# A change to a kernel

A Trainium2 kernel in raw Bass. Each change is traced through the code before it is run; then its result is given, and at the end why.

## The inputs

From the reference program:

~~~python
D_MODEL = 1024
BATCH = 1
SEQ = 1024
DEPTH = 1
CHUNK = 64
HEAD_DIM = 64
ATT_HEADS = (D_MODEL // 2) // HEAD_DIM
ATT_KV_HEADS = ATT_HEADS // 4
ATT_GROUP = ATT_HEADS // ATT_KV_HEADS
WINDOW = 128
WINDOW_CHUNKS = WINDOW // CHUNK
RWKV_HEADS = (D_MODEL // 2) // HEAD_DIM
ATT_WIDTH = ATT_HEADS * HEAD_DIM
KV_WIDTH = ATT_KV_HEADS * HEAD_DIM
RWKV_WIDTH = RWKV_HEADS * HEAD_DIM
MIX_WIDTH = ATT_WIDTH + RWKV_WIDTH
DECAY_LORA = 64
AAA_LORA = 64
GATE_LORA = 128
ATT_PROJ = ATT_WIDTH + 2 * KV_WIDTH
RWKV_PROJ = 3 * RWKV_WIDTH + DECAY_LORA + AAA_LORA + GATE_LORA
IN_PROJ = ATT_PROJ + RWKV_PROJ
ATT_SPLITS = [ATT_WIDTH, ATT_WIDTH + KV_WIDTH]
RWKV_SPLITS = [RWKV_WIDTH, 2 * RWKV_WIDTH, 3 * RWKV_WIDTH,
               3 * RWKV_WIDTH + DECAY_LORA, 3 * RWKV_WIDTH + DECAY_LORA + AAA_LORA]
D_FF = 2816
CONV_WIDTH = 3
NORM_EPS = 1e-6
GN_EPS = HEAD_DIM * 1e-5
kernel_name = "hymba_swa_sink_rwkv7_convglu_sandwich"
_drawn_inputs = setup_inputs
def setup_inputs(seed: int = 0) -> dict:
    key = jax.random.key(seed)
    ks = jax.random.split(key, 24)
    L = DEPTH
    nrm = lambda k, shape, scale: jax.random.normal(k, shape, jnp.float32) * scale
    gain = lambda k, n: 1.0 + nrm(k, (L, n), 0.02)
    return {
        "x": nrm(ks[0], (BATCH, SEQ, D_MODEL), 1.0),
        "norm_mix_pre": gain(ks[1], D_MODEL),
        "w_in": nrm(ks[2], (L, D_MODEL, IN_PROJ), D_MODEL ** -0.5),
        "attn_sinks": nrm(ks[3], (L, ATT_HEADS), 0.5),
        "rwkv_mu": jax.random.uniform(ks[4], (L, RWKV_PROJ), jnp.float32, 0.0, 1.0),
        "rwkv_w0": jax.random.uniform(ks[5], (L, RWKV_WIDTH), jnp.float32, -5.0, 1.0),
        "rwkv_w_w2": nrm(ks[6], (L, DECAY_LORA, RWKV_WIDTH), DECAY_LORA ** -0.5),
        "rwkv_a0": nrm(ks[7], (L, RWKV_WIDTH), 0.1),
        "rwkv_w_a2": nrm(ks[8], (L, AAA_LORA, RWKV_WIDTH), AAA_LORA ** -0.5),
        "rwkv_w_g2": nrm(ks[9], (L, GATE_LORA, RWKV_WIDTH), GATE_LORA ** -0.5),
        "rwkv_k_k": 0.85 + nrm(ks[10], (L, RWKV_WIDTH), 0.05),
        "rwkv_k_a": 1.0 + nrm(ks[11], (L, RWKV_WIDTH), 0.05),
        "rwkv_r_k": nrm(ks[12], (L, RWKV_HEADS, HEAD_DIM), 0.1),
        "rwkv_ln_w": gain(ks[13], RWKV_WIDTH),
        "rwkv_ln_b": nrm(ks[14], (L, RWKV_WIDTH), 0.01),
        "w_out": nrm(ks[15], (L, MIX_WIDTH, D_MODEL), MIX_WIDTH ** -0.5),
        "norm_mix_post": gain(ks[16], D_MODEL),
        "norm_ffn_pre": gain(ks[17], D_MODEL),
        "ffn_w_up": nrm(ks[18], (L, D_MODEL, 2 * D_FF), D_MODEL ** -0.5),
        "ffn_conv_w": nrm(ks[19], (L, CONV_WIDTH, 2 * D_FF), CONV_WIDTH ** -0.5),
        "ffn_conv_b": nrm(ks[20], (L, 2 * D_FF), 0.01),
        "ffn_w_down": nrm(ks[21], (L, D_FF, D_MODEL), D_FF ** -0.5),
        "norm_ffn_post": gain(ks[22], D_MODEL),
    }
def setup_inputs(seed=0):
    import zlib
    import numpy as np
    out = dict(_drawn_inputs(seed))
    spreads = {}
    factors = {'attn_sinks': 3.284,
     'rwkv_ln_w': 3.805,
     'rwkv_ln_b': 7.996,
     'norm_mix_post': 3.477,
     'norm_ffn_pre': 3.439,
     'ffn_conv_b': 6.858,
     'norm_ffn_post': 4.904}
    for name, (base, spread) in spreads.items():
        noise = np.random.default_rng([zlib.crc32(name.encode()), seed]).standard_normal(out[name].shape)
        drawn = base * np.exp(spread * noise) if base else spread * noise
        out[name] = __import__('jax').numpy.asarray(drawn.astype(out[name].dtype))
    for name, factor in factors.items():
        out[name] = (out[name] * factor).astype(out[name].dtype)
    return out
~~~

## The kernel

This version passes the check below. Parts that the changes do not touch are left out, as marked.

~~~python
from contextlib import ExitStack
import numpy as np
import concourse.bass as bass
from concourse import mybir
P = 128
D, SEQ, HALF, FF = 1024, 1024, 512, 2816
HALVES, NT = SEQ // HALF, HALF // P
KT = D // P
CH, HD, HEADS, NP = 64, 64, 8, 4
PJ = FF // P
WIN = 3 * CH
LEVELS = (1, 2, 4, 8, 16, 32)
RAWS, SPLITS = 4, 2
DECAY = float(np.exp(-0.5))
EPS, GN_EPS = 1e-6, HD * 1e-5
# ... lines 16 to 22 left out
class Steps:
# ... lines 24 to 26 left out
    def after(self, name, it=0):
        return self.base + self.names.index(name) + 1 + it * len(self.names)
    def end(self):
        return self.base + len(self.names) * self.times
    def step(self, name):
        assert self.names[self.at % len(self.names)] == name, (self.names[self.at % len(self.names)], name)
        self.at += 1
        return 1
# ... lines 35 to 37 left out
    vec = ["ms", "rstd", "xs0"] + [n for i in range(NT) for n in ([f"xs{i + 1}"] if i < 3 else []) + [f"lo{i}_0", f"lo{i}_1"]]
# ... lines 39 to 41 left out
def loop_steps(more, gated):
    g0, g1, g2 = gate_steps(gated)
    lv = [[f"Y{v}_0", f"Y{v}_1"] for v in range(7)]
    tt = [[f"TT{v}_0", f"TT{v}_1"] for v in range(7)]
# ... lines 46 to 58 left out
    vec = (["RT", "wend", "G0", "G1", "Y1_0", "TT1_0", "Y1_1", "TT1_1", "sb0", "sb1", "MKA0", "mx0", "mx1"]
           + lv[2] + ["sb2"] + tt[2] + ["mx2", "sb3", "mx3", "m", "nm", "sd", "MKA1"] + g0
           + lv[3] + ["MRB0"] + tt[3] + g1 + lv[4] + ["MRB1"] + tt[4] + lv[5] + ["MRK0"] + tt[5] + g2 + ["MRK1", "den", "rden"]
           + lv[6] + tt[6] + (["Lp"] if more else []) + ["bon", "Ha", "PV"]
           + (["AN", "BT", "KT", "Vst"] if more else []) + ["Hb"])
    pool = ["RK", "tab", "Wa"] + (["glw", "glb", "gbv", "gg"] if gated else []) + ["BV", "Wb"] + (["KP", "BP"] if more else [])
    return pe, act, vec, pool
def plan(sems):
    npe, nact, nvec = norm_steps()
    units = [f"u{u}" for u in range(20)]
# ... lines 69 to 71 left out
    phases = {
        "norm": (npe, nact + first, nvec, [], 1),
        "rkv": (units[:4], both, shift, units[:4], 3),
        "lora": (units[:4], both, shift[:8] + [f"kr{p}" for p in range(NP)], units[:4], 1),
        "q": (units[:4] + ["ss", "vt"] + [f"{k}{p}" for p in range(NP) for k in "wa"] + [f"bc{p}" for p in range(NP)],
              ["s0", "e0", "th", "sg", "s1", "e1", "sq0", "sq1", "e2", "sq2", "sq3", "e3", "root"]
# ... lines 78 to 80 left out
              units[:4] + ["zp"], 1),
        "prep": ([], ["E", "Ei", "Ep", "qs", "kw"], ["Lp", "AN", "BT", "KT", "Vst", "scan1", "scan2", "scan3"],
                 ["KP", "BP"], 1),
        "mix_first": (*loop_steps(True, False), 1),
        "mix": (*loop_steps(True, True), NT - 2),
        "mix_end": (*loop_steps(False, True), 1),
        "gate": (["gp"] + [f"tr_{n}" for n in TURNS],
                 ["gb", "hi_a0", "gsq", "hi_a1"] + first + ["groot"] + [f"hi_{n}" for n in TURNS[2:]],
# ... lines 89 to 98 stand in the diff
               units[:4], PJ // 2),
        "down0": (units[:11], [f"s{u}" for u in range(11)] + ["f0", "f1"], ["f2", "f3"], units[:11], 1),
        "down1": (units[:11], [f"s{u}" for u in range(9)] + ["f0", "f1"], ["f2", "f3"], units[:11], 1),
        "last": ([], [f"sq{i}" for i in range(NT)] + ["root"],
                 ["ms", "rstd"] + [f"{k}{i}" for i in range(NT) for k in ("m", "y")], [], 1),
    }
    base = dict(pe=0, act=0, vec=4, pool=3)
    s11 = phases["down0"][1]
    early = {"norm": ([], [], [], [], 1),
             "down0": (units[:5] + [n for i in range(NT) for n in [f"tr{i}_0", f"tr{i}_1", f"u{5 + i}"]] + units[9:11],
                       s11[:3] + ["sq0", "sq1", s11[3], "sq2", "sq3", s11[4], "root"]
                       + [n for i in range(NT) for n in (s11[5 + i], f"hi{i}_0", f"hi{i}_1")] + s11[9:],
                       nvec + ["f2", "f3"], units[:11], 1),
             "down1": (units[:11], s11, ["f2", "f3"], units[:11], 1)}
    halves = []
    for hf in range(HALVES):
        half = {}
        for name, row in phases.items():
            if name == "norm" and hf:
# ... lines 118 to 127 left out
def build(nc, a, out):
    with ExitStack() as ctx:
# ... lines 130 to 140 left out
        bank = [ctx.enter_context(nc.psum_tensor(f"bank{b}", [P, 512], F32)) for b in range(8)]
# ... lines 142 to 153 left out
        gain = sb("gain", [P, D])
        small = sb("small", [P, 64])
# ... lines 156 to 162 left out
        xhi = sb("xhi", [P, KT, HALF], F32R)
        xlo = sb("xlo", [P, KT, HALF], F32R)
# ... lines 165 to 187 left out
        sq = [sb(f"sq{p}", [P, HALF]) for p in range(NP)]
# ... lines 189 to 213 left out
        hres = sb("hres", [P, NT, D])
        fo_at = cursor[0]
        cr = [[sb(f"cr{n}{m}", [P, 2 + HALF]) for m in range(2)] for n in range(2)]
        cc = [[sb(f"cc{n}{m}", [P, HALF]) for m in range(2)] for n in range(2)]
        gl = sb("gl", [P, HALF])
        endF = cursor[0]
# ... lines 220 to 225 stand in the diff
        sems = {e: sem(f"{e}_steps") for e in ("pe", "act", "vec", "pool")}
        const_in, mix_in = sem("const_in"), sem("mix_in")
        w_in_ = [sem(f"w_raw{n}") for n in range(RAWS)]
        x_in, gain_in, h_in, y_out = sem("x_in"), sem("gain_in"), sem("h_in"), sem("y_out")
        halves, order = plan(sems)
        pe_steps, act_steps, vec_steps, pool_steps = (sems[n] for n in ("pe", "act", "vec", "pool"))
        def after(hf, phase, eng, name, it=0):
            return halves[hf][phase][eng].after(name, it)
# ... lines 234 to 243 left out
        class Pass:
            def __init__(self, hf, ph, it=0):
                self.steps, self.it = halves[hf][ph]["vec"], it
                self.step = self.steps.step
            def after(self, name):
                return self.steps.after(name, self.it)
        def begin(e, hf, phase, me):
            steps = halves[hf][phase]
            if hf or phase != "norm":
                e.wait_ge(pe_steps, steps["pe"].base)
                e.wait_ge(act_steps, steps["act"].base)
            e.wait_ge(vec_steps, steps["vec"].base)
            e.wait_ge(pool_steps, steps["pool"].base)
# ... lines 257 to 266 left out
        for hf in range(HALVES):
# ... lines 268 to 271 left out
        def landed(hf, ph, u, it=0):
# ... lines 273 to 303 left out
        def split_lo(e, hf, ph, u, it):
            e.wait_ge(act_steps, hi_done(hf, ph, u, it))
            e.tensor_tensor(wlo[u % SPLITS][:], raw[u % RAWS][:], whi[u % SPLITS][:].bitcast(F32),
                            ALU.subtract).then_inc(pool_steps, halves[hf][ph]["pool"].step(f"u{u}"))
        block = ctx.enter_context(nc.Block())
        @block.sync
        def _(e):
            for dst, src in ((par, "par"), (cst, "cst")):
                e.dma_start(dst[:], a[src]).then_inc(const_in, 16)
            def load(hf, ph, u, it, src, dst=None):
                used = slot_before(hf, ph, u, it, RAWS)
                if used:
                    e.wait_ge(pool_steps, after(used[0], used[1], "pool", f"u{used[2]}", used[3]))
# ... lines 317 to 322 left out
            def x_tiles(hf):
                for i in range(NT):
                    e.dma_start(xr[:, i, :], xrow[:, hf * NT + i, :]).then_inc(x_in, 16)
                e.dma_start(gain[:], a["g_mix_pre"]).then_inc(gain_in, 16)
# ... lines 327 to 331 left out
            for hf in range(HALVES):
# ... lines 333 to 338 left out
                before = halves[hf - 1]["last"] if hf else halves[hf]["norm"]
                e.wait_ge(pe_steps, before["pe"].end())
                e.wait_ge(act_steps, before["act"].end())
                e.wait_ge(vec_steps, before["vec"].end())
# ... lines 343 to 349 left out
                e.wait_ge(act_steps, after(hf, "mix_end", "act", "Y"))
                e.wait_ge(vec_steps, after(hf, "mix_end", "vec", "Hb"))
                e.wait_ge(sems["pe"], halves[hf]["mix_end"]["pe"].end())
                e.dma_start(gain[:], a["g_mix_post"]).then_inc(gain_in, 16)
                for u in range(8):
                    if u == 6:
# ... lines 356 to 371 stand in the diff
                for n in range(2):
                    for u in range(11):
                        if u == 5 and n == 0 and hf + 1 < HALVES:
                            e.wait_ge(vec_steps, halves[hf]["up"]["vec"].end())
                            e.wait_ge(act_steps, halves[hf]["up"]["act"].end())
                            x_tiles(hf + 1)
                        if u == 5 and n == 1:
                            e.wait_ge(vec_steps, halves[hf]["down0"]["vec"].end())
                            e.dma_start(gain[:], a["g_ffn_post"]).then_inc(gain_in, 16)
                        load(hf, f"down{n}", u, 0, wd[:, 2 * u:2 * u + 2, 512 * n:512 * n + 512], r2[u % RAWS])
                if hf + 1 < HALVES:
                    first_units(hf + 1)
                    e.wait_ge(pe_steps, halves[hf]["down1"]["pe"].end())
                for i in range(NT):
                    e.wait_ge(vec_steps, after(hf, "last", "vec", f"y{i}"))
                    e.dma_start(yrow[:, hf * NT + i, :], hres[:, i, :]).then_inc(y_out, 16)
            e.wait_ge(y_out, 16 * NT * HALVES)
        @block.tensor
        def _(e):
# ... lines 391 to 395 left out
            def norm_tile(hf, ph, i, src):
                e.wait_ge(vec_steps, after(hf, ph, "vec", f"xs{i}"))
                for b in range(2):
                    if i >= 2:
                        e.wait_ge(vec_steps, after(hf, ph, "vec", f"lo{i - 2}_{b}"))
                    turn(hf, ph, f"tr{i}_{b}", bank[2 * (i % 2) + b], [src[:, i, P * k:P * k + P] for k in range(4 * b, 4 * b + 4)])
            def columns(hf, ph, u, it, dst):
                e.wait_ge(pool_steps, after(hf, ph, "pool", f"u{u}", it))
                hi = whi[u % SPLITS][:].rearrange("p (k n) -> p k n", k=KT)
                lo = wlo[u % SPLITS][:].rearrange("p (k n) -> p k n", k=KT)
# ... lines 406 to 410 left out
            def rows(hf, ph, u, it, lhs_hi, lhs_lo, k0, banks, first_k, last_k):
                e.wait_ge(pool_steps, after(hf, ph, "pool", f"u{u}", it))
                hi = whi[u % SPLITS][:].rearrange("p (k n) -> p k n", k=2)
                lo = wlo[u % SPLITS][:].rearrange("p (k n) -> p k n", k=2)
# ... lines 415 to 422 left out
            def lora_tiles(hf):
                ph = "q"
                st = halves[hf][ph]["pe"]
                e.wait_ge(act_steps, after(hf, ph, "act", "sq3"))
                for p in range(NP):
                    m = e.matmul(bank[6][0:8, :], ones8[:, p, :], sq[p][:], start=p == 0, stop=p == NP - 1)
                m.then_inc(pe_steps, st.step("ss"))
# ... lines 430 to 627 left out
            for hf in range(HALVES):
                if hf == 0:
                    begin(e, hf, "norm", "pe")
                    for i in range(NT):
                        norm_tile(hf, "norm", i, xr)
                    e.wait_ge(vec_steps, after(hf, "norm", "vec", "lo3_1"))
                else:
                    e.wait_ge(vec_steps, after(hf - 1, "down0", "vec", "lo3_1"))
# ... lines 636 to 648 left out
                begin(e, hf, "mix_first", "pe")
# ... lines 650 to 653 left out
                begin(e, hf, "gate", "pe")
                st = halves[hf]["gate"]["pe"]
                e.matmul(bank[7][:], sg[:, P * (NT - 1):P * NT], wg2[:], start=True, stop=True).then_inc(pe_steps, st.step("gp"))
                for n, name in enumerate(TURNS):
                    i = n % NT
                    if n >= NT:
                        e.wait_ge(vec_steps, after(hf, "gate", "vec", f"lo_a{i}"))
                    if name == "y3":
                        e.wait_ge(pool_steps, after(hf, "gate", "pool", "gg"))
                    turn(hf, "gate", f"tr_{name}", bank[i], [(rows_y if n >= NT else rows_a)[:, i, P * k:P * k + P] for k in range(4)])
                begin(e, hf, "out", "pe")
# ... lines 665 to 673 stand in the diff
                        e.wait_ge(act_steps, after(hf, "up", "act", f"e{'gv'[u % 2]}{u // 2}", g - 1))
                        columns(hf, "up", u, g, bank[u])
                e.wait_ge(vec_steps, after(hf, "up", "vec", "lo1", PJ // 2 - 2))
                for n in range(2):
                    if n:
                        e.wait_ge(act_steps, after(hf, "down0", "act", "f1"))
                        e.wait_ge(vec_steps, after(hf, "down0", "vec", "f3"))
                    for u in range(11):
                        if u == 10 and n == 0:
                            e.wait_ge(vec_steps, after(hf, "up", "vec", "lo1", PJ // 2 - 1))
                        if n == 0 and hf + 1 < HALVES and 5 <= u < 9:
                            norm_tile(hf, "down0", u - 5, xr)
                        rows(hf, f"down{n}", u, 0, ghi, glo, 2 * u, bank[4:8], 0, PJ - 1)
        @block.scalar
        def _(e):
            e.wait_ge(const_in, 32)
            def square(hf, ph, i, src, junk=jk):
                if i:
                    e.wait_ge(act_steps, after(hf, ph, "act", f"sq{i - 1}"))
                e.activation(junk[:], src[:, i, :], ACT.Square, accum_out=small[:, i:i + 1]).then_inc(act_steps, halves[hf][ph]["act"].step(f"sq{i}"))
            def root(hf, ph):
                e.wait_ge(vec_steps, after(hf, ph, "vec", "ms"))
                e.activation(small[:, 8:12], small[:, 4:8], ACT.Sqrt).then_inc(act_steps, halves[hf][ph]["act"].step("root"))
            def columns_hi(hf, ph, i):
                for b in range(2):
                    e.wait_ge(pe_steps, after(hf, ph, "pe", f"tr{i}_{b}"))
                    e.activation(xhi[:, 4 * b:4 * b + 4, P * i:P * i + P],
                                 bank[2 * (i % 2) + b][:].rearrange("p (k n) -> p k n", k=4), ACT.Copy).then_inc(act_steps, halves[hf][ph]["act"].step(f"hi{i}_{b}"))
            def ready(hf, ph, t):
# ... lines 703 to 706 left out
                if ph != "prep":
                    e.wait_ge(vec_steps, after(hf, ph, "vec", "wend", it))
                    e.wait_ge(pool_steps, tile_counts(hf, ph, t - 1)[1]("pool", "BP"))
# ... lines 710 to 715 left out
            def mix_tile(hf, ph, t):
# ... lines 717 to 732 left out
                def ex(h):
                    act(f"ex{h}", pr[:, h, CH:2 * P], scb[:, h, :], ACT.Exp, bias=den8[:, 1, h:h + 1],
                        accum_out=den8[:, 3, h:h + 1])
# ... lines 736 to 738 left out
                e.wait_ge(pool_steps, last("pool", "BV"))
# ... lines 740 to 780 left out
            for hf in range(HALVES):
# ... lines 782 to 821 left out
                def squares(p):
                    k_p = rkv[:, 1, :, P * p:P * p + P]
                    e.activation(sq[p][:].rearrange("p (t n) -> p t n", t=NT), k_p, ACT.Square,
                                 scale=par[:, KK_ + p:KK_ + p + 1]).then_inc(act_steps, st.step(f"sq{p}"))
# ... lines 826 to 838 left out
                e.wait_ge(pe_steps, after(hf, "q", "pe", "ss"))
                e.activation(rn[:, 0, :], bank[6][0:8, :], ACT.Sqrt).then_inc(act_steps, st.step("root"))
                for p in range(NP):
                    for nm, dst_, off, b in (("w", sig, W0, 4), ("a", av, A0, 5)):
                        e.wait_ge(pe_steps, after(hf, "q", "pe", f"{nm}{p}"))
                        e.activation(dst_[:, :, P * p:P * p + P],
                                     bank[b][:].rearrange("p (t n) -> p t n", t=NT), ACT.Sigmoid,
                                     bias=par[:, off + p:off + p + 1]).then_inc(act_steps, st.step(f"{nm}_{p}"))
# ... lines 847 to 855 left out
                begin(e, hf, "gate", "act")
                st = halves[hf]["gate"]["act"]
                def hi(name):
                    n = TURNS.index(name)
                    b, i = n // NT, n % NT
                    e.wait_ge(pe_steps, after(hf, "gate", "pe", f"tr_{name}"))
                    e.activation(xhi[:, 4 * b:4 * b + 4, P * i:P * i + P],
                                 bank[i][:].rearrange("p (k n) -> p k n", k=4), ACT.Copy).then_inc(act_steps, st.step(f"hi_{name}"))
                e.wait_ge(pe_steps, after(hf, "gate", "pe", "gp"))
                e.activation(gb[:], bank[7][:], ACT.Copy).then_inc(act_steps, st.step("gb"))
                hi("a0")
                e.wait_ge(vec_steps, after(hf, "gate", "vec", "gyc"))
                e.activation(gsq[:], gyn[:], ACT.Square).then_inc(act_steps, st.step("gsq"))
                hi("a1")
                for u in range(2):
                    split_hi(e, hf, "out", u, 0, st, f"s{u}")
                e.wait_ge(vec_steps, after(hf, "gate", "vec", "gvar"))
                e.activation(den8[:, 7, :], den8[:, 6, :], ACT.Sqrt).then_inc(act_steps, st.step("groot"))
                for name in TURNS[2:]:
# ... lines 875 to 880 stand in the diff
                        split_hi(e, hf, "up", u - 6, 0, st, f"s{u}")
# ... lines 882 to 897 stand in the diff
                    for u in range(4):
                        n, m, k = u // 2, u % 2, "gv"[u % 2]
                        if u < 2:
                            split_hi(e, hf, "up", u + 2, g, st, f"s{u}")
                        elif last:
                            split_hi(e, hf, "down0", u - 2, 0, st, f"s{u}")
                        else:
                            split_hi(e, hf, "up", u - 2, g + 1, st, f"s{u}")
                        e.wait_ge(pe_steps, after(hf, "up", "pe", f"u{u}", g))
                        e.wait_ge(vec_steps, after(hf, "up", "vec", f"k{k}{n}", g - 1))
                        e.activation(cr[n][m][:, 2:2 + HALF], bank[u][:], ACT.Copy).then_inc(act_steps, st.step(f"e{k}{n}"))
                        if m:
                            e.wait_ge(vec_steps, after(hf, "up", "vec", f"0g{n}", g))
                            e.wait_ge(vec_steps, after(hf, "up", "vec", f"m{1 - n}", g if n else g - 1))
# ... lines 912 to 915 left out
                for n in range(2):
                    ph = f"down{n}"
                    st = halves[hf][ph]["act"]
                    for u in range(11):
# ... lines 920 to 925 left out
                        if n == 0 and hf + 1 < HALVES:
                            if u in (2, 3):
                                e.wait_ge(x_in, 16 * NT * (hf + 2))
                                e.wait_ge(pe_steps, halves[hf]["up"]["pe"].end())
                                square(hf, ph, 2 * u - 4, xr)
                                square(hf, ph, 2 * u - 3, xr)
                            elif u == NT:
                                root(hf, ph)
                            elif 0 <= u - NT - 1 < NT:
                                columns_hi(hf, ph, u - NT - 1)
# ... lines 936 to 938 left out
                begin(e, hf, "last", "act")
                for i in range(NT):
                    square(hf, "last", i, fo, fj)
                root(hf, "last")
        @block.vector
        def _(e):
            for n, cell in enumerate((shcar[:], cvcar[:], vA[:, 0, :], H[0][:])):
                e.memset(cell, 0.0).then_inc(sems["vec"], 1)
            e.wait_ge(const_in, 32)
            def rstd(v, hf, ph):
                e.wait_ge(act_steps, after(hf, ph, "act", "sq3"))
                e.tensor_scalar(small[:, 4:8], small[:, 0:4], 1.0 / D, EPS, ALU.mult, ALU.add).then_inc(vec_steps, v.step("ms"))
# ... lines 951 to 956 stand in the diff
                def scaled(i):
                    e.scalar_tensor_tensor(dst[:, i, :], src[:, i, :], small[:, 12 + i:13 + i], gain[:], ALU.mult, ALU.mult).then_inc(vec_steps, v.step(f"xs{i}"))
                scaled(0)
# ... lines 960 to 969 stand in the diff
                e.wait_ge(act_steps, copied)
                e.wait_ge(vec_steps, v.after(f"b{n}"))
                e.tensor_tensor(shd[:], s[:, 0:HALF], s[:, 1:1 + HALF], ALU.subtract).then_inc(vec_steps, v.step(f"d{n}"))
                e.wait_ge(vec_steps, v.after(f"d{n}"))
                x, y = shd[:], s[:, 1:1 + HALF]
                if four:
                    x, y = (z.rearrange("p (t n) -> p t n", t=NT) for z in (x, y))
                e.scalar_tensor_tensor(dst, x, mu, y, ALU.mult, ALU.add).then_inc(vec_steps, v.step(f"s{n}"))
                e.tensor_copy(car, s[:, HALF:HALF + 1]).then_inc(vec_steps, v.step(f"c{n}"))
            def ready(hf, ph, t, part=2):
                v = Pass(hf, ph, tile_pass(ph, t - 1))
                def tile(x):
                    return x[:, bass.ds(t, 1), :].rearrange("p a d -> p (a d)")
                if part != 1:
                    e.tensor_tensor(Lp[:], tile(L), tile(sig), ALU.subtract).then_inc(vec_steps, v.step("Lp"))
                if part != 0:
                    e.wait_ge(act_steps, after(hf, ph, "act", "Ep", v.it))
                    e.scalar_tensor_tensor(AN[:], tile(kk), -1.0, Ep[:], ALU.mult, ALU.mult).then_inc(vec_steps, v.step("AN"))
                    e.tensor_tensor(BT[:], tile(av), Ei[:], ALU.mult).then_inc(vec_steps, v.step("BT"))
                    e.tensor_tensor(KTl[:], tile(rkv[:, 1]), Ei[:], ALU.mult).then_inc(vec_steps, v.step("KT"))
                    e.tensor_copy(Vst[:], tile(rkv[:, 2])).then_inc(vec_steps, v.step("Vst"))
            def centre(v, t):
                rows = rows_y[:, bass.ds(t, 1), :].rearrange("p a (h n) -> p (a h) n", h=HEADS)
                e.tensor_reduce(den8[:, 8, :], rows, AX, ALU.add).then_inc(vec_steps, v.step("gsum"))
                e.wait_ge(vec_steps, v.after("gsum"))
                e.tensor_scalar(den8[:, 8, :], den8[:, 8, :], 1.0 / HD, None, ALU.mult).then_inc(vec_steps, v.step("gmean"))
                e.wait_ge(vec_steps, v.after("gmean"))
                e.tensor_tensor(gyn[:].rearrange("p (h n) -> p h n", h=HEADS), rows,
                                den8[:, 8, :].unsqueeze(2).to_broadcast([P, HEADS, HD]), ALU.subtract).then_inc(vec_steps, v.step("gyc"))
            def variance(v, squared):
                e.wait_ge(act_steps, squared)
                e.tensor_reduce(den8[:, 6, :], gsq[:].rearrange("p (h n) -> p h n", h=HEADS), AX, ALU.add).then_inc(vec_steps, v.step("gssq"))
                e.wait_ge(vec_steps, v.after("gssq"))
                e.tensor_scalar(den8[:, 6, :], den8[:, 6, :], 1.0 / HD, GN_EPS, ALU.mult, ALU.add).then_inc(vec_steps, v.step("gvar"))
            def scale(v, root):
                e.wait_ge(act_steps, root)
                e.reciprocal(den8[:, 8, :], den8[:, 7, :]).then_inc(vec_steps, v.step("grstd"))
                e.wait_ge(vec_steps, v.after("grstd"))
                g8 = gyn[:].rearrange("p (h n) -> p h n", h=HEADS)
                e.tensor_tensor(g8, g8, den8[:, 8, :].unsqueeze(2).to_broadcast([P, HEADS, HD]), ALU.mult).then_inc(vec_steps, v.step("gyn"))
            def mix_tile(hf, ph, t):
# ... lines 1011 to 1018 left out
                def masked(name, dst, odd, b, mask, src=None):
                    e.wait_ge(pe_steps, done("pe", name))
                    e.tensor_tensor(dst[:, odd], four(b[:]), over(mask), ALU.mult).then_inc(vec_steps, v.step(name))
                def scores(j):
                    h2 = slice(4 * (j % 2) + 2 * (j // 2), 4 * (j % 2) + 2 * (j // 2) + 2)
                    e.wait_ge(pe_steps, done("pe", f"sc{j}"))
                    e.tensor_tensor(scb[:, h2, :], bank[6 + j % 2][:, 0:2 * WIN].rearrange("p (a n) -> p a n", a=2), table[:, h2, :], ALU.add).then_inc(vec_steps, v.step(f"sb{j}"))
                def highest(j):
                    h2 = slice(4 * (j % 2) + 2 * (j // 2), 4 * (j % 2) + 2 * (j // 2) + 2)
                    e.wait_ge(vec_steps, v.after(f"sb{j}"))
                    e.tensor_reduce(den8[:, 0, h2], scb[:, h2, :], AX, ALU.max).then_inc(vec_steps, v.step(f"mx{j}"))
# ... lines 1030 to 1032 left out
                def TT(lv):
                    for odd in range(2):
                        e.wait_ge(pe_steps, done("pe", f"TT{lv}_{odd}"))
                        e.tensor_tensor(Tt[:, odd], four(bank[4 + odd][:]), Tt[:, odd], ALU.add).then_inc(vec_steps, v.step(f"TT{lv}_{odd}"))
                e.wait_ge(pe_steps, last("pe", "YU"))
                e.tensor_tensor(RT[:], tile(rkv[:, 0]), E[:], ALU.mult).then_inc(vec_steps, v.step("RT"))
                e.wait_ge(pool_steps, last("pool", "Wb"))
# ... lines 1040 to 1042 left out
                e.wait_ge(pool_steps, last("pool", "BV"))
                for odd in range(2):
                    masked(f"Y1_{odd}", Yb, odd, bank[4 + odd], level[0])
                    e.wait_ge(vec_steps, v.after(f"Y1_{odd}"))
                    e.tensor_tensor(Tt[:, odd], Yb[:, odd], over(ident), ALU.add).then_inc(vec_steps, v.step(f"TT1_{odd}"))
# ... lines 1048 to 1092 left out
                for c in range(2):
# ... lines 1094 to 1097 left out
                    e.tensor_tensor(H[1 - c][:], HW[:], b[:, 0:NP * HD].rearrange("p (a n) -> p a n", a=NP), ALU.add).then_inc(vec_steps, v.step("H" + nm))
                    if c == 0:
                        e.wait_ge(pe_steps, done("pe", "PV"))
                        e.wait_ge(vec_steps, v.after("rden"))
                        e.tensor_tensor(rows_a[:, bass.ds(t, 1), :].rearrange("p a (h n) -> p (a h) n", h=HEADS), bank[6][:].rearrange("p (h n) -> p h n", h=HEADS),
                                        den8[:, 0, :].unsqueeze(2).to_broadcast([P, HEADS, CH]), ALU.mult).then_inc(vec_steps, v.step("PV"))
                    if c == 0 and ph != "mix_end":
                        e.wait_ge(pool_steps, last("pool", "BP"))
                        ready(hf, ph, t + 1, 1)
            for hf in range(HALVES):
# ... lines 1108 to 1124 left out
                for p in range(NP):
                    e.tensor_scalar(kk[:, :, P * p:P * p + P], rkv[:, 1, :, P * p:P * p + P], par[:, KK_ + p:KK_ + p + 1], None, ALU.mult).then_inc(vec_steps, v.step(f"kr{p}"))
                v = Pass(hf, "q")
                e.wait_ge(act_steps, after(hf, "q", "act", "root"))
                e.tensor_scalar(rn[:, 1, :], rn[:, 0, :], 1e-12, None, ALU.max).then_inc(vec_steps, v.step("nmax"))
                e.wait_ge(vec_steps, v.after("nmax"))
                e.reciprocal(rn[:, 2, :], rn[:, 1, :]).then_inc(vec_steps, v.step("rn"))
                for p in range(NP):
# ... lines 1133 to 1138 left out
                    e.tensor_scalar(tmp, av[part], 1.0, par[:, KA + p:KA + p + 1], ALU.subtract, ALU.mult).then_inc(vec_steps, v.step(f"t{p}"))
                    e.wait_ge(vec_steps, v.after(f"t{p}"))
                    e.scalar_tensor_tensor(k_p, tmp, 1.0, k_p, ALU.add, ALU.mult).then_inc(vec_steps, v.step(f"k{p}"))
                def scan(v, t):
                    e.tensor_tensor_scan(L[:, t, :], chunks[:], sig[:, t, :], 0.0, ALU.mult, ALU.add).then_inc(vec_steps, v.step(f"scan{t}"))
                e.wait_ge(act_steps, after(hf, "q", "act", "w_3"))
                scan(v, 0)
                for p in range(NP):
                    part = (slice(None), slice(None), slice(P * p, P * p + P))
                    e.wait_ge(pe_steps, after(hf, "q", "pe", f"bc{p}"))
                    e.tensor_tensor(kk[part], kk[part], bank[p][:].rearrange("p (t n) -> p t n", t=NT), ALU.mult).then_inc(vec_steps, v.step(f"kn{p}"))
                    e.wait_ge(vec_steps, v.after(f"kn{p}"))
                    e.tensor_tensor(av[part], av[part], kk[part], ALU.mult).then_inc(vec_steps, v.step(f"b{p}"))
                begin(e, hf, "prep", "vec")
                ready(hf, "prep", 0)
                for t in range(1, NT):
                    scan(Pass(hf, "prep"), t)
                begin(e, hf, "mix_first", "vec")
# ... lines 1157 to 1160 left out
                begin(e, hf, "gate", "vec")
                v = Pass(hf, "gate")
                def lo(name):
                    n = TURNS.index(name)
                    b, i = n // NT, n % NT
                    e.wait_ge(act_steps, after(hf, "gate", "act", f"hi_{name}"))
                    cols = (slice(None), slice(4 * b, 4 * b + 4), slice(P * i, P * i + P))
                    e.tensor_tensor(xlo[cols], bank[i][:].rearrange("p (k n) -> p k n", k=4), xhi[cols].bitcast(F32), ALU.subtract).then_inc(vec_steps, v.step(f"lo_{name}"))
                centre(v, NT - 1)
                lo("a0")
                variance(v, after(hf, "gate", "act", "gsq"))
                lo("a1")
                scale(v, after(hf, "gate", "act", "groot"))
# ... lines 1174 to 1196 stand in the diff
                    for n in range(2):
                        def col(first, m):
                            return par[:, bass.ds(g * 2 + (first + PJ * m + n), 1)]
                        gv = list(enumerate("gv"))
                        for m, k in gv:
                            e.tensor_copy(cr[n][m][:, 0:2], cvcar[:, bass.ds(g * 2 + (PJ * m + n), 1), :].rearrange("p a n -> p (a n)")).then_inc(vec_steps, v.step(f"i{k}{n}"))
                        for m, k in gv:
                            e.wait_ge(act_steps, after(hf, "up", "act", f"e{k}{n}", g))
                            e.tensor_scalar(cc[n][m][:], cr[n][m][:, 2:2 + HALF], col(CW + 4 * PJ, m), col(CB, m), ALU.mult, ALU.add).then_inc(vec_steps, v.step(f"c{k}{n}"))
                            for tap in (1, 0):
                                e.wait_ge(vec_steps, v.after(f"{'c' if tap else '1'}{k}{n}"))
                                e.scalar_tensor_tensor(cc[n][m][:], cr[n][m][:, tap:tap + HALF], col(CW + 2 * PJ * tap, m), cc[n][m][:], ALU.mult, ALU.add).then_inc(vec_steps, v.step(f"{tap}{k}{n}"))
                            e.tensor_copy(cvcar[:, bass.ds(g * 2 + (PJ * m + n), 1), :].rearrange("p a n -> p (a n)"), cr[n][m][:, HALF:HALF + 2]).then_inc(vec_steps, v.step(f"k{k}{n}"))
                        e.wait_ge(act_steps, after(hf, "up", "act", f"ge{n}", g))
                        e.wait_ge(vec_steps, v.after(f"0v{n}"))
                        e.tensor_tensor(cc[n][0][:], gl[:], cc[n][1][:], ALU.mult).then_inc(vec_steps, v.step(f"m{n}"))
                        e.wait_ge(vec_steps, v.after(f"m{n}"))
                        part = ghi[:, bass.ds(g * 2 + n, 1), :].rearrange("p a d -> p (a d)")
                        e.tensor_copy(part, cc[n][0][:]).then_inc(vec_steps, v.step(f"hi{n}"))
                        e.wait_ge(vec_steps, v.after(f"hi{n}"))
                        e.tensor_tensor(glo[:, bass.ds(g * 2 + n, 1), :].rearrange("p a d -> p (a d)"), cc[n][0][:], part.bitcast(F32), ALU.subtract).then_inc(vec_steps, v.step(f"lo{n}"))
                for n in range(2):
# ... lines 1219 to 1232 stand in the diff
                    e.tensor_tensor(hres[:, i, :], hres[:, i, :], fo[:, i, :], ALU.add).then_inc(vec_steps, v.step(f"y{i}"))
        @block.gpsimd
        def _(e):
            for cell in (kT[:, 0:P], HW[:], rn[:, 0, :]):
                e.memset(cell, 0.0).then_inc(sems["pool"], 1)
            e.wait_ge(const_in, 32)
            def tt(hf, ph, name, dst, x, y, op):
                e.tensor_tensor(dst, x, y, op).then_inc(pool_steps, halves[hf][ph]["pool"].step(name))
            def ready(hf, ph, t):
# ... lines 1242 to 1245 left out
                tt(hf, ph, "KP", c8(KP), c8(KTl), wc, ALU.mult)
                tt(hf, ph, "BP", c8(BP), c8(BT), wc, ALU.mult)
            def gate(hf, ph, t, scaled, gated):
# ... lines 1249 to 1253 left out
                e.wait_ge(pool_steps, steps.after("glw", it))
                tt(hf, ph, "glb", gyn[:], gyn[:], lnb[:], ALU.add)
                e.wait_ge(pool_steps, steps.after("glb", it))
                tt(hf, ph, "gbv", gyn[:], gyn[:], row(bv), ALU.add)
                e.wait_ge(pool_steps, steps.after("gbv", it))
                e.wait_ge(act_steps, gated)
                tt(hf, ph, "gg", row(rows_y), gyn[:], gb[:], ALU.mult)
            def mix_tile(hf, ph, t):
# ... lines 1262 to 1268 left out
                e.tensor_copy(table[:, :, 0:CH], edge[:]).then_inc(pool_steps, halves[hf][ph]["pool"].step("tab"))
# ... lines 1270 to 1283 left out
            for hf in range(HALVES):
# ... lines 1285 to 1289 left out
                for ph in ("lora", "q"):
                    for u in range(4):
                        split_lo(e, hf, ph, u, 0)
# ... lines 1293 to 1295 left out
                e.memset(pr[:, :, 0:CH], 0.0).then_inc(pool_steps, st.step("zp"))
                begin(e, hf, "prep", "pool")
                ready(hf, "prep", 0)
                begin(e, hf, "mix_first", "pool")
                e.wait_ge(mix_in, 128 * (hf + 1))
                mix_tile(hf, "mix_first", 0)
                with e.Fori(1, NT - 1) as t:
                    mix_tile(hf, "mix", t)
                mix_tile(hf, "mix_end", NT - 1)
                begin(e, hf, "gate", "pool")
                st = halves[hf]["gate"]["pool"]
                e.tensor_copy(kT[:, 0:P], kT[:, HALF:HALF + P]).then_inc(pool_steps, st.step("kT"))
                e.tensor_copy(vA[:, 0, :], vA[:, NT, :]).then_inc(pool_steps, st.step("vA"))
# ... lines 1309 to 1314 stand in the diff
                    for u in range(4):
                        split_lo(e, hf, "up", u, g)
                for n in range(2):
                    for u in range(11):
                        split_lo(e, hf, f"down{n}", u, 0)
def constants():
    f = np.float32
    i = np.arange(P)
# ... lines 1323 to 1384 left out
~~~

## The check

Each version is built for the chip and then run in the instruction-level simulator with its race detector on. The run must end, and the outputs must be finite and agree with the reference within bounds. A version can fail by a data race, a semaphore race, a deadlock, NaN or inf, wrong values, a read of memory that it has not written, or a refusal by the build. The simulator fills memory that was never written with NaN and refuses most reads of bytes that still belong to an earlier tile.

## Change 1, to the kernel above

~~~diff
--- before.py
+++ after.py
@@ -89,10 +89,14 @@
                  gate_steps(True)[0] + ["lo_a0"] + gate_steps(True)[1] + ["lo_a1"] + gate_steps(True)[2]
                  + [f"lo_{n}" for n in TURNS[2:]],
                  ["kT", "vA", "glw", "glb", "gbv", "gg"], 1),
-        "out": (units[:8], [f"s{u}" for u in range(8)], [], units[:8], 1),
-        "post": ([], [f"{k}{i}" for i in range(NT) for k in ("sqa", "sqb", "root")],
-                 [f"{k}{i}" for i in range(NT) for k in ("ss", "ms", "rstd", "ma", "mb", "h")], [], 1),
-        "fnorm": (npe, nact, nvec, [], 1),
+        "out": (units[:8], [f"s{u}" for u in range(5)] + [f"qa{i}" for i in range(NT)] + ["s5", "s6", "s7"],
+                [], units[:8], 1),
+        "post": (npe, [f"qb{i}" for i in range(NT)] + ["proot", "sq0", "root0", "sq1", "root1", "hi0_0", "hi0_1",
+                       "sq2", "root2", "sq3", "root3"] + [f"hi{i}_{b}" for i in range(1, NT) for b in range(2)],
+                 ["ss", "pms", "prstd", "ma0", "mb0", "h0", "ma1", "mb1", "ma2", "mb2", "h2", "ms0", "rstd0", "xs0",
+                  "ma3", "mb3", "h3", "ms1", "rstd1", "xs1", "lo0_0", "lo0_1", "ms2", "rstd2", "xs2",
+                  "ms3", "rstd3", "xs3", "lo1_0", "lo1_1", "lo2_0", "lo2_1", "lo3_0", "lo3_1"],
+                 ["h1"], 1),
         "up": (units[:4], ["s0", "eg0", "s1", "ev0", "ge0", "s2", "eg1", "s3", "ev1", "ge1"],
                [f"{k}{n}" for n in range(2) for k in
                 ("ig", "iv", "cg", "1g", "0g", "kg", "cv", "1v", "0v", "kv", "m", "hi", "lo")],
@@ -220,6 +224,8 @@
         xt_at = free
         xn = nc.alloc_sbuf_tensor_at("s_xn", [P, NT, D], F32, offset=xt_at)
         jk = nc.alloc_sbuf_tensor_at("s_jk", [P, D], F32, offset=xhi_at + KT * HALF * 4)
+        gain2 = nc.alloc_sbuf_tensor_at("s_gain2", [P, D], F32, offset=xt_at + 4096 * NT)
+        pj = nc.alloc_sbuf_tensor_at("s_pj", [P, D], F32, offset=fo_at)
         fj = nc.alloc_sbuf_tensor_at("s_fj", [P, D], F32, offset=xt_at)
         xr, fo = (nc.alloc_sbuf_tensor_at(f"s_{n}", [P, NT, D], F32, offset=fo_at) for n in ("xr", "fo"))
         assert max(endB, endD, endF, cursor[0]) <= nc.sbuf_usable_end
@@ -356,16 +362,16 @@
                         e.wait_ge(pe_steps, halves[hf]["gate"]["pe"].end())
                         e.wait_ge(act_steps, halves[hf]["gate"]["act"].end())
                         e.wait_ge(vec_steps, halves[hf]["gate"]["vec"].end())
+                        e.wait_ge(pool_steps, halves[hf]["gate"]["pool"].end())
                         for i in range(NT):
                             e.dma_start(hres[:, i, :], xrow[:, hf * NT + i, :]).then_inc(h_in, 16)
+                        e.dma_start(gain2[:], a["g_ffn_pre"]).then_inc(h_in, 16)
                     n, k = u // 4, 2 * (u % 4)
                     c = slice(512 * n, 512 * n + 512)
                     load(hf, "out", u, 0, wo.rearrange("(k p) n -> p k n", p=P)[:, k:k + 2, c], r2[u % RAWS])
                 for u in range(4):
                     c = (u % 2) * FF + P * (u // 2)
                     load(hf, "up", u, 0, wu[:, :, c:c + P], r3[u])
-                e.wait_ge(vec_steps, halves[hf]["post"]["vec"].end())
-                e.dma_start(gain[:], a["g_ffn_pre"]).then_inc(gain_in, 16)
                 with e.Fori(1, PJ // 2) as g:
                     for u in range(4):
                         load(hf, "up", u, g, wu[:, :, bass.ds(g * 256 + ((u % 2) * FF + P * (u // 2)), P)], r3[u])
@@ -665,9 +671,8 @@
                 for u in range(8):
                     n = u // 4
                     rows(hf, "out", u, 0, xhi, xlo, 2 * (u % 4), bank[4 * n:4 * n + 4], 0, KT - 1)
-                begin(e, hf, "fnorm", "pe")
                 for i in range(NT):
-                    norm_tile(hf, "fnorm", i, xn)
+                    norm_tile(hf, "post", i, xn)
                 begin(e, hf, "up", "pe")
                 with e.Fori(0, PJ // 2) as g:
                     for u in range(4):
@@ -875,6 +880,12 @@
                     hi(name)
                 st = halves[hf]["out"]["act"]
                 for u in range(8):
+                    if u == 5:
+                        e.wait_ge(pe_steps, after(hf, "out", "pe", "u3"))
+                        for i in range(NT):
+                            if i:
+                                e.wait_ge(act_steps, after(hf, "out", "act", f"qa{i - 1}"))
+                            e.activation(pj[:, 0:512], bank[i][:], ACT.Square, accum_out=small[:, 16 + i:17 + i]).then_inc(act_steps, st.step(f"qa{i}"))
                     if u < 6:
                         split_hi(e, hf, "out", u + 2, 0, st, f"s{u}")
                     else:
@@ -882,16 +893,24 @@
                 begin(e, hf, "post", "act")
                 st = halves[hf]["post"]["act"]
                 for i in range(NT):
-                    e.activation(jk[:, 0:512], bank[i][:], ACT.Square, accum_out=small[:, 16:17]).then_inc(act_steps, st.step(f"sqa{i}"))
-                    e.activation(jk[:, 512:1024], bank[4 + i][:], ACT.Square, accum_out=small[:, 17:18]).then_inc(act_steps, st.step(f"sqb{i}"))
+                    if i:
+                        e.wait_ge(act_steps, after(hf, "post", "act", f"qb{i - 1}"))
+                    e.activation(pj[:, 0:512], bank[4 + i][:], ACT.Square, accum_out=small[:, 20 + i:21 + i]).then_inc(act_steps, st.step(f"qb{i}"))
+                e.wait_ge(vec_steps, after(hf, "post", "vec", "pms"))
+                e.activation(small[:, 28:32], small[:, 24:28], ACT.Sqrt).then_inc(act_steps, st.step("proot"))
+                for i in range(NT):
+                    if i == 1:
+                        e.wait_ge(pool_steps, after(hf, "post", "pool", "h1"))
+                    else:
+                        e.wait_ge(vec_steps, after(hf, "post", "vec", f"h{i}"))
+                    e.wait_ge(act_steps, after(hf, "post", "act", f"sq{i - 1}" if i else "qb3"))
+                    e.activation(pj[:], hres[:, i, :], ACT.Square, accum_out=small[:, i:i + 1]).then_inc(act_steps, st.step(f"sq{i}"))
                     e.wait_ge(vec_steps, after(hf, "post", "vec", f"ms{i}"))
-                    e.activation(small[:, 20:21], small[:, 19:20], ACT.Sqrt).then_inc(act_steps, st.step(f"root{i}"))
-                begin(e, hf, "fnorm", "act")
-                for i in range(NT):
-                    square(hf, "fnorm", i, hres)
-                root(hf, "fnorm")
-                for i in range(NT):
-                    columns_hi(hf, "fnorm", i)
+                    e.activation(small[:, 8 + i:9 + i], small[:, 4 + i:5 + i], ACT.Sqrt).then_inc(act_steps, st.step(f"root{i}"))
+                    if i == 1:
+                        columns_hi(hf, "post", 0)
+                for i in range(1, NT):
+                    columns_hi(hf, "post", i)
                 begin(e, hf, "up", "act")
                 st = halves[hf]["up"]["act"]
                 def hidden(g, last):
@@ -951,6 +970,11 @@
                 e.wait_ge(act_steps, after(hf, ph, "act", "root"))
                 e.reciprocal(small[:, 12:16], small[:, 8:12]).then_inc(vec_steps, v.step("rstd"))
                 e.wait_ge(vec_steps, v.after("rstd"))
+            def columns_lo(v, hf, ph, i):
+                for b in range(2):
+                    e.wait_ge(act_steps, after(hf, ph, "act", f"hi{i}_{b}"))
+                    cols = (slice(None), slice(4 * b, 4 * b + 4), slice(P * i, P * i + P))
+                    e.tensor_tensor(xlo[cols], bank[2 * (i % 2) + b][:].rearrange("p (k n) -> p k n", k=4), xhi[cols].bitcast(F32), ALU.subtract).then_inc(vec_steps, v.step(f"lo{i}_{b}"))
             def norm(v, hf, ph, src, dst, gains):
                 rstd(v, hf, ph)
                 e.wait_ge(gain_in, 16 * gains)
@@ -960,10 +984,7 @@
                 for i in range(NT):
                     if i + 1 < NT:
                         scaled(i + 1)
-                    for b in range(2):
-                        e.wait_ge(act_steps, after(hf, ph, "act", f"hi{i}_{b}"))
-                        cols = (slice(None), slice(4 * b, 4 * b + 4), slice(P * i, P * i + P))
-                        e.tensor_tensor(xlo[cols], bank[2 * (i % 2) + b][:].rearrange("p (k n) -> p k n", k=4), xhi[cols].bitcast(F32), ALU.subtract).then_inc(vec_steps, v.step(f"lo{i}_{b}"))
+                    columns_lo(v, hf, ph, i)
             def shift_tile(v, n, copied, mu, car, dst, four=True):
                 s = shr[n % 2]
                 e.tensor_copy(s[:, 0:1], car).then_inc(vec_steps, v.step(f"b{n}"))
@@ -1174,23 +1195,44 @@
                 for name in TURNS[2:]:
                     lo(name)
                 begin(e, hf, "post", "vec")
-                e.wait_ge(gain_in, 16 * (4 * hf + 2))
-                e.wait_ge(h_in, 16 * NT * (hf + 1))
                 v = Pass(hf, "post")
-                for i in range(NT):
-                    e.wait_ge(act_steps, after(hf, "post", "act", f"sqb{i}"))
-                    e.tensor_tensor(small[:, 18:19], small[:, 16:17], small[:, 17:18], ALU.add).then_inc(vec_steps, v.step(f"ss{i}"))
-                    e.wait_ge(vec_steps, v.after(f"ss{i}"))
-                    e.tensor_scalar(small[:, 19:20], small[:, 18:19], 1.0 / D, EPS, ALU.mult, ALU.add).then_inc(vec_steps, v.step(f"ms{i}"))
-                    e.wait_ge(act_steps, after(hf, "post", "act", f"root{i}"))
-                    e.reciprocal(small[:, 21:22], small[:, 20:21]).then_inc(vec_steps, v.step(f"rstd{i}"))
-                    e.wait_ge(vec_steps, v.after(f"rstd{i}"))
-                    e.scalar_tensor_tensor(xn[:, i, 0:512], bank[i][:], small[:, 21:22], gain[:, 0:512], ALU.mult, ALU.mult).then_inc(vec_steps, v.step(f"ma{i}"))
-                    e.scalar_tensor_tensor(xn[:, i, 512:1024], bank[4 + i][:], small[:, 21:22], gain[:, 512:1024], ALU.mult, ALU.mult).then_inc(vec_steps, v.step(f"mb{i}"))
+                e.wait_ge(act_steps, after(hf, "post", "act", "qb3"))
+                e.tensor_tensor(small[:, 24:28], small[:, 16:20], small[:, 20:24], ALU.add).then_inc(vec_steps, v.step("ss"))
+                e.wait_ge(vec_steps, v.after("ss"))
+                e.tensor_scalar(small[:, 24:28], small[:, 24:28], 1.0 / D, EPS, ALU.mult, ALU.add).then_inc(vec_steps, v.step("pms"))
+                e.wait_ge(act_steps, after(hf, "post", "act", "proot"))
+                e.reciprocal(small[:, 40:44], small[:, 28:32]).then_inc(vec_steps, v.step("prstd"))
+                e.wait_ge(vec_steps, v.after("prstd"))
+                e.wait_ge(gain_in, 16 * (3 * hf + 2))
+                e.wait_ge(h_in, 16 * (NT + 1) * (hf + 1))
+                def mixture(i):
+                    e.scalar_tensor_tensor(xn[:, i, 0:512], bank[i][:], small[:, 40 + i:41 + i], gain[:, 0:512], ALU.mult, ALU.mult).then_inc(vec_steps, v.step(f"ma{i}"))
+                    e.scalar_tensor_tensor(xn[:, i, 512:1024], bank[4 + i][:], small[:, 40 + i:41 + i], gain[:, 512:1024], ALU.mult, ALU.mult).then_inc(vec_steps, v.step(f"mb{i}"))
+                def residual(i):
                     e.wait_ge(vec_steps, v.after(f"mb{i}"))
                     e.tensor_tensor(hres[:, i, :], hres[:, i, :], xn[:, i, :], ALU.add).then_inc(vec_steps, v.step(f"h{i}"))
-                begin(e, hf, "fnorm", "vec")
-                norm(Pass(hf, "fnorm"), hf, "fnorm", hres, xn, 4 * hf + 3)
+                def normalised(i):
+                    e.wait_ge(act_steps, after(hf, "post", "act", f"sq{i}"))
+                    e.tensor_scalar(small[:, 4 + i:5 + i], small[:, i:i + 1], 1.0 / D, EPS, ALU.mult, ALU.add).then_inc(vec_steps, v.step(f"ms{i}"))
+                    e.wait_ge(act_steps, after(hf, "post", "act", f"root{i}"))
+                    e.reciprocal(small[:, 12 + i:13 + i], small[:, 8 + i:9 + i]).then_inc(vec_steps, v.step(f"rstd{i}"))
+                    e.wait_ge(vec_steps, v.after(f"rstd{i}"))
+                    e.scalar_tensor_tensor(xn[:, i, :], hres[:, i, :], small[:, 12 + i:13 + i], gain2[:], ALU.mult, ALU.mult).then_inc(vec_steps, v.step(f"xs{i}"))
+                mixture(0)
+                residual(0)
+                mixture(1)
+                mixture(2)
+                residual(2)
+                normalised(0)
+                mixture(3)
+                residual(3)
+                normalised(1)
+                columns_lo(v, hf, "post", 0)
+                normalised(2)
+                normalised(3)
+                columns_lo(v, hf, "post", 1)
+                columns_lo(v, hf, "post", 2)
+                columns_lo(v, hf, "post", 3)
                 begin(e, hf, "up", "vec")
                 with e.Fori(0, PJ // 2) as g:
                     v = Pass(hf, "up", g)
@@ -1219,14 +1261,14 @@
                     ph = f"down{n}"
                     v = Pass(hf, ph)
                     if n == 0 and hf + 1 < HALVES:
-                        norm(v, hf, ph, xr, xr, 4)
+                        norm(v, hf, ph, xr, xr, 3)
                     e.wait_ge(pe_steps, after(hf, ph, "pe", "u10"))
                     for i in (2, 3):
                         e.tensor_copy(fo[:, i, 512 * n:512 * n + 512], bank[4 + i][:]).then_inc(vec_steps, v.step(f"f{i}"))
                 begin(e, hf, "last", "vec")
                 v = Pass(hf, "last")
                 rstd(v, hf, "last")
-                e.wait_ge(gain_in, 16 * (5 + 3 * hf))
+                e.wait_ge(gain_in, 16 * (4 + 2 * hf))
                 for i in range(NT):
                     e.scalar_tensor_tensor(fo[:, i, :], fo[:, i, :], small[:, 12 + i:13 + i], gain[:], ALU.mult, ALU.mult).then_inc(vec_steps, v.step(f"m{i}"))
                     e.wait_ge(vec_steps, v.after(f"m{i}"))
@@ -1309,6 +1351,8 @@
                 gate(hf, "gate", NT - 1, after(hf, "gate", "vec", "gyn"), after(hf, "gate", "act", "gb"))
                 for u in range(8):
                     split_lo(e, hf, "out", u, 0)
+                e.wait_ge(vec_steps, after(hf, "post", "vec", "mb1"))
+                tt(hf, "post", "h1", hres[:, 1, :], hres[:, 1, :], xn[:, 1, :], ALU.add)
                 for u in range(4):
                     split_lo(e, hf, "up", u, 0)
                 with e.Fori(1, PJ // 2) as g:
~~~

### Trace

1. Hunks in order.
   - Plan: `out` gains `qa0..3` on ScalarE. `post` absorbs `fnorm`, with new pe/act/vec lists and one pool step `h1`.
   - Buffers: `gain2` at `xt_at + 4096 * NT`, `pj` at `fo_at`.
   - Sync: one more wait (gate's pool end), a `gain2` DMA on `h_in`, and the old `g_ffn_pre` load into `gain` removed with its wait on `post` vec.
   - PE: `begin(... "fnorm")` removed; `norm_tile` runs under `post`.
   - ScalarE: squares of banks 0-3 inside `out`, then `qb`, `proot`, `sq`, `root`, `hi`.
   - VectorE: `columns_lo` factored out, `post` rewritten, `gain_in` counts changed.
   - GpSimd: `h1` added between the `out` and `up` splits.

2. Step lists against issue order, since `step` asserts names.
   - ScalarE `out`: u=0..4 give s0..s4; u=5 first gives qa0..qa3, then s5; then s6, s7. Equal to the list.
   - ScalarE `post`: qb0..3, proot, sq0, root0, sq1, root1, hi0_0, hi0_1, sq2, root2, sq3, root3, hi1..hi3. Equal.
   - VectorE `post`: ss, pms, prstd, ma0, mb0, h0, ma1, mb1, ma2, mb2, h2, ms0, rstd0, xs0, ma3, mb3, h3, ms1, rstd1, xs1, lo0_0, lo0_1, ms2, rstd2, xs2, ms3, rstd3, xs3, lo1..lo3. Equal.
   - Pool: `h1` stands between `out` u7 and `up` u0, where the plan has it.

3. Early `qa` squares: may ScalarE read banks 0-3 while PE is still in `out`? `rows` puts u=0..3 in `bank[0:4]` and u=4..7 in `bank[4:8]`. The wait is `after(hf, "out", "pe", "u3")`, so banks 0-3 are finished and PE works in 4-7. The Trainium skill's PSUM page makes the same bank and quadrant the hazard; these banks are disjoint. Could this wait stall? PE u3 needs pool u3, which needs the high half of unit 3, made at s1. ScalarE has already issued through s4 (unit 6). No cycle there.

4. `pj` shares bytes with `xr`, `fo` and whatever F buffers begin at `fo_at`. ScalarE has no printed `begin` for `out`. PE does, however: `begin(e, hf, "out", "pe")` waits for the gate ends of all four engines before u0, so seeing u3 orders every gate-phase access before qa0. Successive `pj` writes are chained by `qa{i-1}`, `begin` of post, `qb{i-1}`, `qb3` and `sq{i-1}`. The next user, `cr` in `up`, comes after `begin(... "up")`, which waits for the act end of `post`.

5. Removed PE `begin` for `fnorm`: which waits went? It waited for `post` on ScalarE and VectorE, freeing banks 0-7. Tile 0 writes banks 0 and 1 after `xs0`. The vec count for `xs0` is past ma0 and ma1, the VectorE readers of banks 0 and 1. The act readers qa0, qa1 precede post. Tile 1 writes banks 2, 3 after `xs1`, past ma2 and ma3. Tile 2 returns to banks 0, 1 after `lo0_b`, itself after `hi0_b`. Tile 3 waits `xs3` and `lo1_b`. While PE writes 0 and 1 for tile 0, VectorE may read 3 and 7 (ma3, mb3): separate banks. Each `lo` follows the `hi` of its own bank, so VectorE and ScalarE do not meet in one bank.

6. Does `xhi`/`xlo` get rewritten under `out`'s matmuls? `columns_hi` follows `begin(e, hf, "post", "act")`, which needs pe at the end of `out`; VectorE's `begin` does likewise. Junk writes to `jk`, which overlays `xhi`, are gone from post, so interleaved squares cannot spoil tile 0's `hi0`.

7. `h1` on GpSimd reads `xn[:, 1, :]` and reads and writes `hres[:, 1, :]`, all SBUF fp32, legal there. It waits `mb1`, and VectorE waited on `h_in` before ma0, so the DMA of `hres` is ordered too. `sq1` waits `h1`; ms1 waits sq1; xs1 overwrites `xn[:, 1, :]` only after that chain, closing the WAR. For tiles 0, 2, 3, `sq{i}` waits `h{i}` and `xs{i}` stands behind `sq{i}`.

8. Can pool waiting on mb1 lock out VectorE? mb1 needs the ends of `out`: act s6, s7 (up units 0, 1), pe u7, pool u7. Pool's u7 precedes `h1`. The raw loads for up 0, 1 reuse slots of out 4, 5 and wait for pool steps that have passed. Nothing required waits for `up` u0 on pool.

9. Cross-engine chain in post: qb3 → ss/pms → proot → prstd → h0 → sq0 → ms0 → root0 → rstd0/xs0 → tr0. ScalarE then needs h1 and ms1; VectorE reaches ms1 after h3, not needing later ScalarE work beyond sq1. After root1, ScalarE does hi0, which needs tr0, available; lo0 follows. sq2, sq3 need h2, h3, already issued before. hi1 needs tr1; tr2 needs lo0 and xs2; tr3 needs xs3 and lo1. No cycle.

10. Scalars in `small`: qa 16-19, qb 20-23, sums 24-27, roots 28-31, reciprocals 40-43, inner 0-15. All fit in 64 columns, and each consumed value has a wait: `ss` before the in-place `pms`, `prstd` before ma, `rstd{i}` before xs. The Trainium skill warns that a VectorE statistic read by the next operation without a semaphore is stale; these waits close that.

11. Counts of `gain_in`. Half 0: mix_pre 16, mix_post 32; then mix_pre for half 1 gives 48, ffn_post 64. Half 1: mix_post 80, ffn_post 96. Waits: 3*0+2 = 2 → 32; norm in down0, 3 → 48; last, 4 → 64; post, 5 → 80; last, 6 → 96. All match. Each earlier load is consumed before the next: the dropped wait on post vec guarded only the removed load, and `x_tiles(1)` now overwrites `gain` after the `up` vec end, beyond mb3.

12. `h_in`: four rows plus `gain2` give 80 per half; the wait is `16 * (NT + 1) * (hf + 1)` = 80, 160. Only the complete sum is awaited, so five DMAs in flight cannot satisfy it early.

13. Placement of `gain2`: `xn` takes 4*4096 = 16384 bytes from `xt_at`, and `gain2` the next 4096, so they do not overlap. The definition of `free` and the layout of the earlier regions are left out, and the printed assert does not name this end; the total cannot be formed. The load happens after all four gate ends, pool's included, which covers gate-phase users of aliased bytes. `fj` is only the first 4096 bytes. In half 1 any `up`/`down` aliases precede those waits as well.

14. Weighing: no printed line leaves an unordered access, wrong count or wait cycle. The riskiest access is PE's transpose into banks 0 and 1 without a `begin`, closed by `norm_tile`'s wait on `xs0`, behind ma1. The residual doubt is the unseen placement of `gain2`. The forecast is that the check will pass.

Verdict before the run: it passes the check (chance of passing: 83 in 100).

### Result

The version passed the check.

## Why change 1 passed

A near version failed with a data race:

~~~text
RaceCondition: Single-core race (core 0)
READ(s_hres_136) without proper synchronization with prior op WRITE(s_hres_136) which is Pool instruction #86, but this READ is only synchronized with Pool instructions through #84.
Prior Instruction I-10402 :  PL TensorTensor wait:S[vec_steps]>=368 out=[dt.float32@s_hres_136_set+1024:[[4096, 128], [1, 1024]]] in=[dt.float32@s_hres_136_set+1024:[[4096, 128], [1, 1024]], dt.float32@s_xn_146_set+1024:[[4096, 128], [1, 1024]]] op=AluOpType.add  update:S[pool_steps]++1
[cut]
~~~

From that version to this one:

~~~diff
--- before.py
+++ after.py
@@ -95,6 +95,6 @@
                        "sq2", "root2", "sq3", "root3"] + [f"hi{i}_{b}" for i in range(1, NT) for b in range(2)],
                  ["ss", "pms", "prstd", "ma0", "mb0", "h0", "ma1", "mb1", "ma2", "mb2", "h2", "ms0", "rstd0", "xs0",
-                  "ma3", "mb3", "h3", "ms1", "rstd1", "xs1", "lo0_0", "lo0_1", "ms2", "rstd2", "xs2", "lo1_0", "lo1_1",
-                  "ms3", "rstd3", "xs3", "lo2_0", "lo2_1", "lo3_0", "lo3_1"],
+                  "ma3", "mb3", "h3", "ms1", "rstd1", "xs1", "lo0_0", "lo0_1", "ms2", "rstd2", "xs2",
+                  "ms3", "rstd3", "xs3", "lo1_0", "lo1_1", "lo2_0", "lo2_1", "lo3_0", "lo3_1"],
                  ["h1"], 1),
         "up": (units[:4], ["s0", "eg0", "s1", "ev0", "ge0", "s2", "eg1", "s3", "ev1", "ge1"],
@@ -1230,6 +1230,6 @@
                 columns_lo(v, hf, "post", 0)
                 normalised(2)
+                normalised(3)
                 columns_lo(v, hf, "post", 1)
-                normalised(3)
                 columns_lo(v, hf, "post", 2)
                 columns_lo(v, hf, "post", 3)
@@ -1352,9 +1352,7 @@
                 for u in range(8):
                     split_lo(e, hf, "out", u, 0)
-                for u in range(2):
-                    split_lo(e, hf, "up", u, 0)
                 e.wait_ge(vec_steps, after(hf, "post", "vec", "mb1"))
                 tt(hf, "post", "h1", hres[:, 1, :], hres[:, 1, :], xn[:, 1, :], ALU.add)
-                for u in range(2, 4):
+                for u in range(4):
                     split_lo(e, hf, "up", u, 0)
                 with e.Fori(1, PJ // 2) as g:
~~~

The fragile place is the single Pool step `h1`. `post` counts it through the shared semaphore `pool_steps`: the plan lists `["h1"]` before the four `up` units, so `after(hf, "post", "pool", "h1")` is the count one past the end of `out`. That number means "h1 done" only if `h1` is the first Pool increment after `out`. In the passing version `tt(hf, "post", "h1", ...)` stands directly after the eight `out` splits and before `split_lo(e, hf, "up", u, 0)`, so the wait before `sq1` covers the write of `hres[:, 1, :]`.

The near version issued two `up` splits first. `step` asserts names only within one phase, so the build kept quiet, and the first split's increment satisfied the wait. The message fits: the write at offset 1024 is Pool #86, while the read is ordered only through #84. The two numbers differ by two, exactly the shift made by two splits. The part of the message printed here does not name the reader; it is likely `sq1`, whose printed wait asks for `h1`.

The deciding rule, from the code, is that a wait by count requires issue order on the engine to equal plan order; the message confirms it.

On a chip. No chip run of this version is shown, and a pass in the simulator leaves that open.

The trace in hindsight. The forecast was right. Step 2 decided it: "`h1` stands between `out` u7 and `up` u0, where the plan has it", which is the exact point the near version breaks; step 7 then ties `sq1` to `h1`. One detail of step 6 is false: `jk` does not overlay `xhi`. Its offset is `xhi_at + KT * HALF * 4`, the first byte past the 16384 bytes that `xhi` takes per partition, which by the order of the definitions is likely `xlo`; junk squares there would endanger the `lo` columns, not `hi0`. The step's conclusion stands, since `post` now writes its junk to `pj`. The recounts hold: `gain_in` 32, 48, 64, 80, 96; `h_in` 80 and 160; `xn` 16384 bytes. Step 13 left open where `gain2` lies, because `free` is not printed; the pass settles that for the simulator only.

To carry over. When an instruction that signals a shared step counter is added or moved on one engine, compare its place in that engine's program with the order of the phases in the plan, since a per-phase name assertion does not see an exchange between phases.
